# A change to a kernel

A Trainium2 kernel in Tile. Each change is traced through the code before it is run; then its result is given, and at the end why.

## The inputs

From the reference program:

~~~python
D_MODEL = 1024
BATCH = 1
SEQ = 1024
DEPTH = 1
CTX_LEN = 256
GRID_W = 64
GLA_HEADS = 4
GLA_DK = 128
GLA_DV = 256
GLA_KW = GLA_HEADS * GLA_DK
GLA_VW = GLA_HEADS * GLA_DV
GATE_RANK = 16
GATE_NORM = 16.0
CHUNK = 64
ROPE_BASE = 10000.0
POOL_WINDOWS = (2, 4, 8, 16)
POOL_GROUPS = 4
POOL_W = D_MODEL
POOL_GW = POOL_W // POOL_GROUPS
EPS = 1e-6
IN_SPLITS = (GLA_KW, GLA_KW, GLA_VW, GLA_VW, GATE_RANK, GATE_RANK, POOL_W, POOL_W, D_MODEL, D_MODEL)
D_IN = 2 * GLA_KW + 2 * GLA_VW + 2 * GATE_RANK + 2 * POOL_W + 2 * D_MODEL
kernel_name = "hybrid_gla_pool_prefix_dit"
_drawn_inputs = setup_inputs
def setup_inputs(seed: int = 0) -> dict:
    key = jax.random.key(seed)
    ks = jax.random.split(key, 24)
    f32 = jnp.float32
    nrm = lambda k, s, sc: jax.random.normal(k, s, f32) * sc
    return {
        "x": nrm(ks[0], (BATCH, SEQ, D_MODEL), 1.0),
        "c": nrm(ks[1], (BATCH, D_MODEL), 1.0),
        "ctx": nrm(ks[2], (BATCH, CTX_LEN, D_MODEL), 1.0),
        "c_ctx": nrm(ks[3], (D_MODEL,), 1.0),
        "w_mod": nrm(ks[4], (DEPTH, D_MODEL, 3 * D_MODEL), D_MODEL ** -0.5),
        "b_mod": nrm(ks[5], (DEPTH, 3 * D_MODEL), 0.01),
        "norm_g": 1.0 + nrm(ks[6], (DEPTH, D_MODEL), 0.1),
        "w_in": nrm(ks[7], (DEPTH, D_MODEL, D_IN), D_MODEL ** -0.5),
        "w_gate_up_f": nrm(ks[8], (DEPTH, GATE_RANK, GLA_KW), GATE_RANK ** -0.5),
        "b_gate_f": jax.random.uniform(ks[9], (DEPTH, GLA_KW), f32, 1.0, 5.0),
        "w_gate_up_b": nrm(ks[10], (DEPTH, GATE_RANK, GLA_KW), GATE_RANK ** -0.5),
        "b_gate_b": jax.random.uniform(ks[11], (DEPTH, GLA_KW), f32, 1.0, 5.0),
        "gla_norm_g": 1.0 + nrm(ks[12], (DEPTH, GLA_DV), 0.1),
        "w_pool": nrm(ks[13], (DEPTH, POOL_GROUPS, POOL_GW, POOL_GW), POOL_GW ** -0.5),
        "pool_scale": 1.0 + nrm(ks[14], (DEPTH, POOL_W), 0.1),
        "w_branch_a": nrm(ks[15], (DEPTH, GLA_VW, D_MODEL), GLA_VW ** -0.5),
        "w_branch_b": nrm(ks[16], (DEPTH, POOL_W, D_MODEL), POOL_W ** -0.5),
        "w_out": nrm(ks[17], (DEPTH, D_MODEL, D_MODEL), D_MODEL ** -0.5),
        "final_norm_g": 1.0 + nrm(ks[18], (D_MODEL,), 0.1),
    }
def setup_inputs(seed=0):
    import zlib
    import numpy as np
    out = dict(_drawn_inputs(seed))
    spreads = {}
    factors = {'b_mod': 4.914}
    for name, (base, spread) in spreads.items():
        noise = np.random.default_rng([zlib.crc32(name.encode()), seed]).standard_normal(out[name].shape)
        drawn = base * np.exp(spread * noise) if base else spread * noise
        out[name] = __import__('jax').numpy.asarray(drawn.astype(out[name].dtype))
    for name, factor in factors.items():
        out[name] = (out[name] * factor).astype(out[name].dtype)
    return out
~~~

## The kernel

This version passes the check below. Parts that the changes do not touch are left out, as marked.

~~~python
from contextlib import ExitStack
import numpy as np
import concourse.bass as bass
import concourse.tile as tile
from concourse import mybir
from concourse._compat import with_exitstack
F32 = mybir.dt.float32
F32R = mybir.dt.float32r
U8 = mybir.dt.uint8
AF = mybir.ActivationFunctionType
ALU = mybir.AluOpType
P = 128
D = 1024
KT = D // P
L = 1024
LC = 256
NH = 4
HALF = 512
CPH = HALF // P
INV_NORM = 1.0 / 16.0
EPS = 1e-6
LEVELS = (64, 32, 16, 8, 4, 2, 1)
WINDOWS = (2, 4, 8, 16)
PAD = 8
O_Q, O_K, O_V, O_ZA, O_LR, O_UB, O_ZB, O_GA, O_GB = 0, 512, 1024, 2048, 3072, 3104, 4128, 5152, 6176
R_C, R_CC, R_BSH, R_BSC, R_NG, R_PS, R_BF, R_BB, R_GG, N_ROWS = 0, 8, 16, 24, 32, 40, 48, 52, 56, 58
C_ID, C_ONE, C_M, C_CNT, N_CONST = 0, 128, 256, 258, 284
BUFS = dict(h=32, wr=2, wh=4, wl=4, z=2, t8=1, lr=4, s2=8, sw=2, v=8, qk=8, bx=2, A=2, kt=2, S=6, S0=4, on=1,
            tb=4, dec=4, r2=4)
BANKS = dict(pj=3, sc=2, o=1, st=1, tr=1)
@with_exitstack
def hybrid_kernel(ctx: ExitStack, tc: tile.TileContext, x, ctx_in, rows, w_mod, b_gate_row,
                  w_in, w_up_f, w_up_b, w_pool, w_a, w_b, w_out, fin_g, consts, masks, rope, out):
    nc = tc.nc
    sb = ctx.enter_context(tc.tile_pool(name="sb", bufs=1))
    ps = ctx.enter_context(tc.tile_pool(name="ps", bufs=1, space=bass.MemoryType.PSUM))
    dr = ctx.enter_context(tc.tile_pool(name="dr", bufs=1, space=bass.MemoryType.DRAM))
    n_tiles = [0]
    def T(tag, shape, dt=F32):
        n_tiles[0] += 1
        return sb.tile(shape, dt, name=f"{tag}_{n_tiles[0]}", tag=tag, bufs=BUFS[tag])
    def PT(tag):
        n_tiles[0] += 1
        return ps.tile([P, HALF], F32, name=f"p{tag}_{n_tiles[0]}", tag=tag, bufs=BANKS[tag])
    def const(name, shape, dt=F32):
        return sb.tile(shape, dt, name=name)
    def act(out, in_, func=AF.Copy, **kw):
        return nc.scalar.activation(out, in_, func, **kw)
    def tt(out, a, b, op):
        return nc.vector.tensor_tensor(out=out, in0=a, in1=b, op=op)
    def ts(out, a, s1, op0, s2=None, op1=None):
        if op1 is None:
            return nc.vector.tensor_scalar(out=out, in0=a, scalar1=s1, scalar2=None, op0=op0)
        return nc.vector.tensor_scalar(out=out, in0=a, scalar1=s1, scalar2=s2, op0=op0, op1=op1)
    def stt(out, a, s, b, op0, op1):
        return nc.vector.scalar_tensor_tensor(out=out, in0=a, scalar=s, in1=b, op0=op0, op1=op1)
    def mm(out, lhsT, rhs, start, stop):
        return nc.tensor.matmul(out, lhsT=lhsT, rhs=rhs, start=start, stop=stop)
    def load(out, in_):
        return nc.sync.dma_start(out=out, in_=in_)
    def split(hi, lo, src):
        act(hi, src)
        tt(lo, src, hi.bitcast(F32), ALU.subtract)
    def chunks(ap, n=P):
        return ap.rearrange("p (c n) -> p c n", n=n)
    cst = const("cst", [P, N_CONST])
    load(cst, consts)
    ident = cst[:, C_ID:C_ID + P]
    ones = cst[:, C_ONE:C_ONE + P]
    m_lo = cst[:, C_M:C_M + 1]
    m_sgn = cst[:, C_M + 1:C_M + 2]
    rows_sb = T("on", [N_ROWS, P])
    load(rows_sb, rows)
    cols = const("cols", [P, N_ROWS])
    pcol = PT("tr")
    nc.tensor.transpose(pcol[:, :N_ROWS], rows_sb, ident[:N_ROWS, :N_ROWS])
    silc = const("silc", [P, KT, 2])
    act(silc.rearrange("p k s -> p s k"), chunks(pcol[:, R_C:R_C + 16], KT), AF.Silu)
    act(cols, pcol[:, :N_ROWS])
    b1 = const("b1", [P, KT])
    ts(b1, cols[:, R_BSC:R_BSC + KT], 1.0, ALU.add)
    mhalf = const("mhalf", [P, 1])
    nc.vector.memset(mhalf, -0.5)
    msk = const("msk", [P, len(LEVELS), P], U8)
    pow_in = const("pow_in", [P, 10])
    rstd0 = const("rstd0", [P, 10])
    ssq = const("ssq", [P, 10, 2])
    junk = T("A", [P, HALF])
    xs = [None] * 10
    def load_x(t, tags):
        src = ctx_in[t * P:(t + 1) * P] if t < 2 else x[(t - 2) * P:(t - 1) * P]
        xs[t] = [T(tags[dh], [P, HALF]) for dh in range(2)]
        for dh in range(2):
            load(xs[t][dh], src[:, dh * HALF:(dh + 1) * HALF])
    def normalise(t):
        for dh in range(2):
            act(junk, xs[t][dh], AF.Square, accum_out=ssq[:, t, dh:dh + 1])
        tt(pow_in[:, t:t + 1], ssq[:, t, 0:1], ssq[:, t, 1:2], ALU.add)
        ts(pow_in[:, t:t + 1], pow_in[:, t:t + 1], 1.0 / D, ALU.mult, EPS, ALU.add)
        nc.gpsimd.tensor_tensor(out=rstd0[:, t:t + 1], in0=pow_in[:, t:t + 1], in1=mhalf, op=ALU.pow)
        for dh in range(2):
            ts(xs[t][dh], xs[t][dh], rstd0[:, t:t + 1], ALU.mult)
    def load_half(g):
        for t in range(4):
            load_x(2 + g * 4 + t, [("v", "qk")[g]] * 2)
        for t in range(4):
            normalise(2 + g * 4 + t)
    def low_rank_weights():
        wraw = T("wr", [P, KT, 32])
        load(wraw, w_in[:, O_LR:O_LR + 32].rearrange("(k p) n -> p k n", p=P))
        wlh, wll = T("wh", [P, KT, 32], F32R), T("wl", [P, KT, 32], F32R)
        split(wlh, wll, wraw)
        wlr = T("z", [P, KT, 2, 2, 2, 16], F32R)
        for d in range(2):
            for part, srcw in enumerate((wlh, wll)):
                for rep in range(2):
                    act(wlr[:, :, d, part, rep, :], srcw[:, :, d * 16:(d + 1) * 16].bitcast(F32))
        wup = T("wr", [P, HALF])
        for rep in range(4):
            load(wup[rep * 16:(rep + 1) * 16], w_up_f)
            load(wup[64 + rep * 16:64 + (rep + 1) * 16], w_up_b)
        wup_hi, wup_lo = T("lr", [P, HALF], F32R), T("lr", [P, HALF], F32R)
        split(wup_hi, wup_lo, wup)
        return wlr, wup_hi, wup_lo
    sA = const("sA", [P, KT, 2])
    shA = const("shA", [P, KT, 2])
    pmt = PT("o")
    sil4 = const("sil4", [P, KT, 4])
    nc.gpsimd.memset(sil4, 0.0)
    act(sil4[:, :, 0:2], silc)
    cs4 = const("cs4", [P, KT, 4], F32R)
    split(cs4[:, :, 0:2], cs4[:, :, 2:4], silc)
    for b in range(4):
        s_, half_ = b % 2, b // 2
        c0 = s_ * D + half_ * HALF
        pm = PT("st" if b % 2 else "tr")
        if b == 2:
            wlr, wup_hi, wup_lo = low_rank_weights()
            for t in range(2):
                load_x(t, ["S0", "S0"])
            for t in range(2):
                normalise(t)
        for kt in range(KT):
            w = T("h", [P, HALF])
            load(w, w_mod[kt * P:(kt + 1) * P, c0:c0 + HALF])
            if kt % 2 == 0:
                mm(pm[:4], sil4[:, kt, :], w, kt == 0, kt == KT - 1)
                continue
            hi, lo = T("wh", [P, HALF], F32R), T("wl", [P, HALF], F32R)
            split(hi, lo, w)
            mm(pm[:4], cs4[:, kt, :], hi, kt == 0, False)
            mm(pm[:4], cs4[:, kt, :], lo, False, kt == KT - 1)
        mrow = T("on", [4, HALF])
        act(mrow, pm[:4])
        for i in range(4):
            nc.tensor.transpose(pmt[:, b * 16 + i * 4:b * 16 + i * 4 + 4], mrow[:, i * P:(i + 1) * P], ident[:4, :4])
        mv = chunks(pmt[:, b * 16:b * 16 + 16], 4)
        ks = slice(half_ * 4, half_ * 4 + 4)
        col4 = lambda ap: chunks(ap, 1).to_broadcast([P, 4, 2])
        if s_ == 0:
            tt(shA[:, ks, :], mv[:, :, 2:4], col4(cols[:, R_BSH + half_ * 4:R_BSH + half_ * 4 + 4]), ALU.add)
            tt(shA[:, ks, :], shA[:, ks, :], mv[:, :, 0:2], ALU.add)
        else:
            tt(sA[:, ks, :], mv[:, :, 2:4], col4(b1[:, ks]), ALU.add)
            tt(sA[:, ks, :], sA[:, ks, :], mv[:, :, 0:2], ALU.add)
            tt(sA[:, ks, :], sA[:, ks, :], col4(cols[:, R_NG + half_ * 4:R_NG + half_ * 4 + 4]), ALU.mult)
    def modulate(kt, t0, n, c, ptag):
        pt = PT(ptag)
        for i in range(n // P):
            nc.tensor.transpose(pt[:, i * P:(i + 1) * P],
                                xs[t0 + i][kt // 4][:, (kt % 4) * P:(kt % 4 + 1) * P], ident)
        return pt[:, :n], sA[:, kt, c:c + 1], shA[:, kt, c:c + 1]
    hc = [None] * KT
    for kt in range(KT):
        if kt % 2 == 0:
            hc2 = T("s2", [P, 2, LC])
        hc[kt] = hc2[:, kt % 2, :]
        pt, sc_c, sh_c = modulate(kt, 0, LC, 1, "pj" if kt % 2 else "sc")
        act(hc[kt], pt, AF.Identity, scale=sc_c, bias=sh_c)
    hH = [[None] * KT for _ in range(2)]
    hL = [[None] * KT for _ in range(2)]
    def latent_half(g):
        for kt in range(KT):
            hH[g][kt], hL[g][kt] = T("h", [P, HALF], F32R), T("h", [P, HALF], F32R)
            pt, sc_c, sh_c = modulate(kt, 2 + g * 4, HALF, 0, "sc")
            hf = T("kt", [P, HALF])
            if kt % 2:
                act(hf, pt, AF.Identity, scale=sc_c, bias=sh_c)
                act(hH[g][kt], hf)
            else:
                act(hH[g][kt], pt, AF.Identity, scale=sc_c, bias=sh_c)
                ts(hf, pt, sc_c, ALU.mult, sh_c, ALU.add)
            tt(hL[g][kt], hf, hH[g][kt].bitcast(F32), ALU.subtract)
    def wslot(src, shape, col_scale=None):
        _, nk, n = shape
        per = HALF // n
        parts = []
        with tc.high_priority():
            raw = T("wr", shape)
            load(raw, src)
            if col_scale is not None:
                tt(raw, raw, col_scale.rearrange("p (k n) -> p k n", k=1).to_broadcast(shape), ALU.mult)
            for k0 in range(0, nk, per):
                kn = min(per, nk - k0)
                hi, lo = T("wh", [P, kn, n], F32R), T("wl", [P, kn, n], F32R)
                split(hi, lo, raw[:, k0:k0 + kn, :])
                parts += [(hi[:, i, :], lo[:, i, :]) for i in range(kn)]
        return parts
    def wcols(w, c0, n=P):
        return w[:, c0:c0 + n].rearrange("(k p) n -> p k n", p=P)
    def wquad(w, c0, col_scale=None):
        parts = []
        for kh in range(2):
            src = w[kh * HALF:(kh + 1) * HALF, c0:c0 + 256]
            parts += wslot(src.rearrange("(k p) n -> p k n", p=P), [P, 4, 256], col_scale)
        return parts
    def proj_t(w, rhs_hi, rhs_lo, n):
        pt = PT("pj")
        nk = len(w)
        for k in range(nk):
            whi, wlo = w[k]
            mm(pt[:, :n], whi, rhs_hi[k], k == 0, False)
            mm(pt[:, :n], whi, rhs_lo[k], False, False)
            mm(pt[:, :n], wlo, rhs_hi[k], False, k == nk - 1)
        return pt
    def proj_n(w, lhs_hi, lhs_lo, tok):
        pt = PT("pj")
        for k in range(KT):
            whi, wlo = w[k]
            mm(pt[:, :256], lhs_hi[k][:, tok], whi, k == 0, False)
            mm(pt[:, :256], lhs_hi[k][:, tok], wlo, False, False)
            mm(pt[:, :256], lhs_lo[k][:, tok], whi, False, k == KT - 1)
        return pt
    R = [None] * 3
    def low_rank(seg, rh, rl):
        n = LC if seg == 0 else HALF
        pt = PT("pj")
        for k in range(KT):
            wl_k = wlr[:, k].rearrange("p d a r n -> p (d a r n)")
            if seg == 0:
                mm(pt[:, :n], wl_k.bitcast(F32), rh[k], k == 0, k == KT - 1)
            else:
                mm(pt[:, :n], wl_k, rh[k], k == 0, False)
                mm(pt[:, :n], wl_k, rl[k], False, k == KT - 1)
        hi_t, t_t = T("sw", [P, HALF], F32R), T("sw", [P, HALF])
        act(hi_t[:, :n], pt[:, :n])
        act(t_t[:, :n], pt[:, :n], scale=m_lo)
        R[seg] = T("lr", [P, HALF], F32R)
        stt(R[seg][:, :n], hi_t[:, :n].bitcast(F32), m_sgn, t_t[:, :n], ALU.mult, ALU.add)
    def gate_in(pt, h, d, seg, n):
        rr = R[seg][64 * d:64 * d + 64, :n]
        for i, w in enumerate((wup_hi, wup_lo)):
            mm(pt, w[64 * d:64 * d + 64, h * P:(h + 1) * P], rr, i == 0, i == 1)
        return cols[:, R_BF + 4 * d + h:R_BF + 4 * d + h + 1]
    def scan(out, src, init):
        nc.vector.tensor_tensor_scan(out=out, data0=ones[:, :out.shape[-1]], data1=src, initial=init,
                                     op0=ALU.mult, op1=ALU.add)
    S0 = [None] * NH
    def ctx_gates():
        e = T("t8", [P, NH, 2, LC])
        xm = [T("bx", [P, 2, 2, LC]) for _ in range(2)]
        for h in range(NH):
            pt = PT("o")
            for d in range(2):
                pd = pt[:, d * LC:(d + 1) * LC]
                bcol = gate_in(pd, h, d, 0, LC)
                act(e[:, h, d, :], pd, AF.Abs, bias=bcol)
                ts(xm[h // 2][:, h % 2, d, :], pd, bcol, ALU.add, 0.0, ALU.min)
        act(e, e, AF.Exp, scale=-1.0)
        act(e, e, AF.Ln, bias=1.0)
        for h in range(NH):
            ls = xm[h // 2][:, h % 2]
            tt(ls, ls, e[:, h], ALU.subtract)
            for c in range(2):
                c0, c1 = c * P, (c + 1) * P
                scan(e[:, h, 0, c0:c1], ls[:, 0, c0:c1], e[:, h, 0, c0 - 1:c0] if c else 0.0)
            scan(e[:, h, 1, 1:P], ls[:, 1, 0:P - 1], 0.0)
            scan(e[:, h, 1, P:LC], ls[:, 1, P - 1:LC - 1], e[:, h, 1, P - 1:P])
        nc.gpsimd.memset(e[:, :, 1, 0:1], 0.0)
        return e
    def transpose_k(src, tag):
        pt = PT("tr")
        for i in range(CPH):
            nc.tensor.transpose(pt[:, i * P:(i + 1) * P], src[:, i * P:(i + 1) * P], ident)
        kT = T(tag, [P, CPH, P])
        act(kT, chunks(pt))
        return kT
    def ctx_weights(src, shape):
        n_ctx[0] += 1
        w = T("z" if n_ctx[0] % 3 == 2 else "wr", shape)
        load(w, src)
        return w
    n_ctx = [0]
    def ctx_proj(h):
        wk = ctx_weights(wcols(w_in, O_K + h * P), [P, KT, P])
        pc = PT("pj")
        for k in range(KT):
            mm(pc[:, :LC], wk[:, k, :], hc[k], k == 0, k == KT - 1)
        kc = T("s2", [P, LC])
        act(kc, pc[:, :LC])
        vc = T("S", [P, 2, 256])
        pv = chunks(PT("pj"), 256)
        wv = []
        for kh in range(2):
            src = w_in[kh * HALF:(kh + 1) * HALF, O_V + h * 256:O_V + (h + 1) * 256]
            wv.append(ctx_weights(src.rearrange("(k p) n -> p k n", p=P), [P, 4, 256]))
        for t in range(2):
            for k in range(KT):
                mm(pv[:, t, :], hc[k][:, t * P:(t + 1) * P], wv[k // 4][:, k % 4, :], k == 0, k == KT - 1)
        act(vc, pv)
        return kc, vc
    def ctx_state(h, kc, vc):
        bc, xc = e_ctx[:, h, 0, :], e_ctx[:, h, 1, :]
        kk = T("bx", [P, 2, LC])
        tt(kk[:, 0, :], bc[:, LC - 1:LC].to_broadcast([P, LC]), bc, ALU.subtract)
        act(kk[:, 0, :], kk[:, 0, :], AF.Exp, scale=INV_NORM)
        act(kk[:, 1, :], xc, AF.Exp, scale=INV_NORM)
        tt(kk, kk, kc.rearrange("p (d n) -> p d n", d=1).to_broadcast([P, 2, LC]), ALU.mult)
        kT = transpose_k(kk.rearrange("p d n -> p (d n)"), "on")
        pt = PT("st")
        for d in range(2):
            for c in range(2):
                mm(pt[:, d * 256:(d + 1) * 256], kT[:, d * 2 + c, :], vc[:, c, :], c == 0, c == 1)
        S0[h] = T("S0", [P, 2, 256])
        act(S0[h], chunks(pt, 256))
    def rope_apply(pt, hf, scale):
        q = T("qk", [P, HALF])
        act(q, pt, scale=scale)
        sw = T("sw", [P, HALF])
        for a in range(2):
            for b in range(2):
                o = a * 64 + b * 32
                i = a * 64 + (1 - b) * 32
                load(sw[o:o + 32], q[i:i + 32])
        sl = slice(hf * HALF, (hf + 1) * HALF)
        tt(q, q, cosT[:, sl], ALU.mult)
        tt(sw, sw, sinT[:, sl], ALU.mult)
        tt(q, q, sw, ALU.add)
        return q
    def head_proj(h):
        st = {"q": [None, None], "k": [None, None], "v": []}
        wv = wquad(w_in, O_V + h * 256)
        for t in range(8):
            if t % 2 == 0:
                vt = T("v", [P, 2, 256])
            pt = proj_n(wv, hH[t // CPH], hL[t // CPH], slice((t % CPH) * P, (t % CPH + 1) * P))
            act(vt[:, t % 2, :], pt[:, :256])
            st["v"].append(vt[:, t % 2, :])
        wk = wslot(wcols(w_in, O_K + h * P), [P, KT, P])
        for hf in range(2):
            st["k"][hf] = rope_apply(proj_t(wk, hH[hf], hL[hf], HALF), hf, 1.0)
        wq = wslot(wcols(w_in, O_Q + h * P), [P, KT, P])
        for hf in range(2):
            st["q"][hf] = rope_apply(proj_t(wq, hH[hf], hL[hf], HALF), hf, float(P) ** -0.5)
        return st
    def gates(h):
        e, xm, tb = [None, None], [None, None], [None, None]
        for hf in (1, 0):
            e[hf] = T("bx", [P, 2, HALF])
            xm[hf] = [T("s2", [P, HALF]) for _ in range(2)]
            for d in range(2):
                pt = PT("pj")
                bcol = gate_in(pt, h, d, hf + 1, HALF)
                act(e[hf][:, d, :], pt, AF.Abs, bias=bcol)
                ts(xm[hf][d], pt, bcol, ALU.add, 0.0, ALU.min)
        for hf in (1, 0):
            act(e[hf], e[hf], AF.Exp, scale=-1.0)
        for hf in (1, 0):
            act(e[hf], e[hf], AF.Ln, bias=1.0)
        for hf in (1, 0):
            for d in range(2):
                tt(xm[hf][d], xm[hf][d], e[hf][:, d, :], ALU.subtract)
            bt, xt = e[hf][:, 0, :], e[hf][:, 1, :]
            for c in range(CPH):
                c0, c1 = c * P, (c + 1) * P
                scan(xt[:, c0 + 1:c1], xm[hf][1][:, c0:c1 - 1], 0.0)
                scan(bt[:, c0:c1], xm[hf][0][:, c0:c1], 0.0)
            nc.gpsimd.memset(chunks(xt)[:, :, 0:1], 0.0)
            tb[hf] = T("tb", [P, CPH])
            tt(tb[hf], chunks(xt)[:, :, P - 1], chunks(xm[hf][1])[:, :, P - 1], ALU.add)
        return [t[:, 0, :] for t in e], [t[:, 1, :] for t in e], tb
    def scaled_exp(dst, src, k):
        act(dst, src, AF.Exp, scale=INV_NORM)
        tt(dst, dst, k, ALU.mult)
    def level_scores(hl, li, A, q, k, B, X):
        nb = HALF // (2 * hl)
        Bv, Xv = chunks(B, 2 * hl), chunks(X, 2 * hl)
        bm = Bv[:, :, hl - 1:hl].to_broadcast([P, nb, hl])
        xm = Xv[:, :, hl:hl + 1].to_broadcast([P, nb, hl])
        eq = T("s2", [P, HALF])
        eqv = chunks(eq, 2 * hl)
        tt(eqv[:, :, hl:], Bv[:, :, hl:], bm, ALU.subtract)
        tt(eqv[:, :, :hl], xm, Xv[:, :, :hl], ALU.subtract)
        scaled_exp(eq, eq, q)
        ek = k
        if hl > 1:
            ek = T("s2", [P, HALF])
            ekv = chunks(ek, 2 * hl)
            tt(ekv[:, :, :hl], bm, Bv[:, :, :hl], ALU.subtract)
            tt(ekv[:, :, hl:], Xv[:, :, hl:], xm, ALU.subtract)
            scaled_exp(ek, ek, k)
        pl = PT("sc")
        for c in range(CPH):
            cs = slice(c * P, (c + 1) * P)
            mm(pl[:, cs], ek[:, cs], eq[:, cs], True, True)
        nc.vector.copy_predicated(A, msk[:, li:li + 1, :].to_broadcast([P, CPH, P]), chunks(pl))
    def gla(h, st):
        q, k, v = st["q"], st["k"], st["v"]
        B, X, TB = gates(h)
        wz = [wslot(wcols(w_in, O_ZA + h * 256 + m * P), [P, KT, P]) for m in range(2)]
        ga = [T("z", [P, L + 2 * PAD]) for _ in range(2)]
        for m in range(2):
            for hf in range(2):
                act(ga[m][:, hf * HALF:(hf + 1) * HALF], proj_t(wz[m], hH[hf], hL[hf], HALF))
            act(ga[m][:, :L], ga[m][:, :L], AF.Silu)
        ST = [T("S", [P, 2, 256]) for _ in range(6)]
        slots = [t[:, i, :] for t in ST for i in range(2)]
        Sb = slots[:7] + [S0[h][:, 1, :]]
        Sf = [S0[h][:, 0, :]] + slots[7:11] + slots[:3]
        dec = [None, None]
        for hf in (1, 0):
            dec[hf] = T("dec", [P, 2, CPH])
            act(dec[hf][:, 0, :], chunks(B[hf])[:, :, P - 1], AF.Exp, scale=INV_NORM)
            act(dec[hf][:, 1, :], TB[hf], AF.Exp, scale=INV_NORM)
        for hf in (1, 0):
            kb = T("s2", [P, HALF])
            scaled_exp(kb, X[hf], k[hf])
            kT = transpose_k(kb, "kt")
            for c in range(CPH - 1, -1, -1):
# ... lines 430 to 432 left out
                if c % 2 == 1:
                    pt = chunks(PT("st"), 256)
                mm(pt[:, c % 2, :], kT[:, c, :], v[ch], True, True)
                stt(Sb[ch - 1], Sb[ch], dec[hf][:, 1, c:c + 1], pt[:, c % 2, :], ALU.mult, ALU.add)
        for hf in range(2):
            A = T("A", [P, CPH, P])
            pd = PT("sc")
            for c in range(CPH):
                cs = slice(c * P, (c + 1) * P)
                mm(pd[:, cs], k[hf][:, cs], q[hf][:, cs], True, True)
            stt(A, chunks(pd), 2.0, ident.rearrange("p (c n) -> p c n", c=1).to_broadcast([P, CPH, P]),
                ALU.mult, ALU.mult)
            for li, hl in enumerate(LEVELS):
                level_scores(hl, li, A, q[hf], k[hf], B[hf], X[hf])
# ... lines 447 to 455 left out
            for c in range(CPH):
# ... lines 457 to 459 left out
                if c % 2 == 0:
                    pt = chunks(PT("st"), 256)
                mm(pt[:, c % 2, :], kT[:, c, :], v[ch], True, True)
                stt(Sf[ch + 1], Sf[ch], dec[hf][:, 0, c:c + 1], pt[:, c % 2, :], ALU.mult, ALU.add)
            for cp in range(2):
                po = chunks(PT("o"), 256)
                on = T("on", [P, 2, 256])
                r2 = T("r2", [P, 3, 2])
                for j in range(2):
                    c = cp * 2 + j
                    ch = hf * CPH + c
                    cs = slice(c * P, (c + 1) * P)
                    mm(po[:, j, :], A[:, c, :], v[ch], True, False)
                    mm(po[:, j, :], qf[:, cs], Sf[ch], False, False)
                    mm(po[:, j, :], qb[:, cs], Sb[ch], False, True)
                    act(on[:, j, :], po[:, j, :], AF.Square, accum_out=r2[:, 0, j:j + 1])
                ts(r2[:, 1, :], r2[:, 0, :], 1.0 / 256, ALU.mult, EPS, ALU.add)
                nc.gpsimd.tensor_tensor(out=r2[:, 2, :], in0=r2[:, 1, :], in1=mhalf.to_broadcast([P, 2]), op=ALU.pow)
                for j in range(2):
                    act(on[:, j, :], po[:, j, :], scale=r2[:, 2, j:j + 1])
                ptr = PT("tr")
                for m in range(2):
                    for j in range(2):
                        nc.tensor.transpose(ptr[:, m * 256 + j * P:m * 256 + (j + 1) * P],
                                            on[:, j, m * P:(m + 1) * P], ident)
                for m in range(2):
                    ch = hf * CPH + cp * 2
                    gs = ga[m][:, ch * P:(ch + 2) * P]
                    stt(gs, ptr[:, m * 256:(m + 1) * 256], cols[:, R_GG + m:R_GG + m + 1], gs,
                        ALU.mult, ALU.mult)
        for m in range(2):
            load(ga_dram[2 * h + m], ga[m][:, :L])
    low_rank(0, hc, None)
    kv = [ctx_proj(0)]
    load_half(0)
    e_ctx = ctx_gates()
    latent_half(0)
    load_half(1)
    kv.append(ctx_proj(1))
    low_rank(1, hH[0], hL[0])
    latent_half(1)
    ctx_state(0, *kv[0])
    ctx_state(1, *kv[1])
    kv.append(ctx_proj(2))
    low_rank(2, hH[1], hL[1])
    kv.append(ctx_proj(3))
    ctx_state(2, *kv[2])
    ctx_state(3, *kv[3])
    msk_f = T("t8", [P, len(LEVELS), P])
    load(msk_f, masks)
    nc.vector.tensor_copy(msk, msk_f)
    rope_t = T("t8", [P, 2, L])
    load(rope_t, rope)
    cosT, sinT = rope_t[:, 0, :], rope_t[:, 1, :]
    ga_dram = [dr.tile([P, L], F32, name=f"ga{i}") for i in range(2 * NH)]
    st = head_proj(0)
    for h in range(NH):
        gla(h, st)
        if h + 1 < NH:
            st = head_proj(h + 1)
    def pool_gate(g):
        zb = [[None, None], [None, None]]
        for m in range(2):
            wz = wslot(wcols(w_in, O_ZB + g * 256 + m * P), [P, KT, P])
            for hf in range(2):
                zb[m][hf] = T("qk", [P, HALF])
                act(zb[m][hf], proj_t(wz, hH[hf], hL[hf], HALF), AF.Silu)
        return zb
    OPS = ("R11", "T2", "T3", "T1", "R21", "T4", "R22")
    gb_dram = [{n: dr.tile([P, HALF], F32, name=f"gb{g}_{n}") for n in OPS} for g in range(4)]
    cnt0 = [C_CNT + sum(WINDOWS[:g]) - g for g in range(4)]
    def pool_pad():
        u = T("t8", [P, 2, L + 2 * PAD])
        nc.gpsimd.memset(u[:, :, :PAD], 0.0)
        nc.gpsimd.memset(u[:, :, PAD + L:], 0.0)
        return u
    def pool_u(g):
        u = pool_pad()
        for m in range(2):
            wu = wslot(wcols(w_in, O_UB + g * 256 + m * P), [P, KT, P])
            for hf in range(2):
                act(u[:, m, PAD + hf * HALF:PAD + (hf + 1) * HALF], proj_t(wu, hH[hf], hL[hf], HALF))
        return u
    def pool_diff(g, u):
# ... lines 544 to 553 left out
        sv = s[cur][:, PAD:PAD + L]
        for c0, n, t0 in ((cnt0[g], half, 0), (cnt0[g] + half, half - 1, L - half + 1)):
            if n:
                tt(sv[:, t0:t0 + n], sv[:, t0:t0 + n], cst[:, c0:c0 + n], ALU.mult)
        stt(sv, sv, 1.0 / w, u[:, PAD:PAD + L], ALU.mult, ALU.subtract)
        res = []
        for hf in range(2):
# ... lines 561 to 576 left out
    def pool_mix(g, d, zb):
        wp = wslot(w_pool[g].rearrange("(k p) n -> p k n", p=P), [P, 2, 256])
        for m in range(2):
            kt = 2 * g + m
            wpm = [tuple(t[:, m * P:(m + 1) * P] for t in pair) for pair in wp]
            for hf in range(2):
                pt = proj_t(wpm, [d[i][hf][0] for i in range(2)], [d[i][hf][1] for i in range(2)], HALF)
                z_ = zb[m][hf]
                stt(z_, pt, cols[:, R_PS + kt:R_PS + kt + 1], z_, ALU.mult, ALU.mult)
        block_values(g, zb[0][0], zb[0][1], zb[1][1], zb[1][0])
# ... lines 587 to 602 left out
    def half(ap, hf):
        return ap[:, hf * HALF:(hf + 1) * HALF]
    def f(t):
        return t.bitcast(F32)
    def block_operands(o, val):
        def put(n, v):
            if n not in o:
                o[n] = slot2(tags[n])
                split(*o[n], v)
# ... lines 612 to 622 left out
    def operands_h(g, tags, temps):
        k0, k1 = 2 * g, 2 * g + 1
        o = {"R11": (hH[0][k0], hL[0][k0]), "R21": (hH[0][k1], hL[0][k1]), "R22": (hH[1][k1], hL[1][k1])}
        val = [T(t, [P, HALF]) for t in temps]
        for v, (hf, kt) in zip(val, ((0, k0), (1, k0), (1, k1), (0, k1))):
            tt(v, f(hH[hf][kt]), f(hL[hf][kt]), ALU.add)
        return block_operands(o, val + [tags])
    def operands_dram(src, tags):
        o = {}
        for n in OPS:
            raw = T("qk", [P, HALF])
            load(raw, src[n])
            o[n] = slot2(tags[n])
            split(*o[n], raw)
        return o
    n_pieces = [0]
    piece_tag = ["h"]
    def block_weights(w, c0):
        raw = [T("wr", [P, 4, 256]) for _ in range(2)]
        for j in range(2):
            load(raw[j], w[:, c0:c0 + 256].rearrange("(g j p) n -> j p g n", j=2, p=P)[j])
        (l11, l21), (l12, l22) = [(r[:, :, :P], r[:, :, P:]) for r in raw]
        def piece():
            n_pieces[0] += 1
            th, tl = (("wh", "wl"), ("wh", "wl"), (piece_tag[0],) * 2)[n_pieces[0] % 3]
            return T(th, [P, 4, P], F32R), T(tl, [P, 4, P], F32R)
        res = {}
        def put(n, v):
            res[n] = piece()
            split(*res[n], v)
# ... lines 653 to 665 left out
    PRODUCTS = (("L11", "R11"), ("S2", "T2"), ("S3", "T3"), ("S1", "T1"), ("L12", "R21"), ("L22", "T4"), ("S4", "R22"))
    BANK_CYCLE = ("pj", "sc", "pj", "sc", "pj")
    n_banks = [0]
    def block_product(w, c0, ops, outs, post, by_rows=False, pre=None):
        with tc.high_priority():
            wt = block_weights(w, c0)
# ... lines 672 to 674 left out
        def part(pt, i, g):
            (a_hi, a_lo), (x_hi, x_lo) = wt[PRODUCTS[i][0]], ops[g][PRODUCTS[i][1]]
            mm(pt, a_hi[:, g, :], x_hi, g == 0, False)
            mm(pt, a_hi[:, g, :], x_lo, False, False)
            mm(pt, a_lo[:, g, :], x_hi, False, g == 3)
# ... lines 680 to 715 left out
    order = (3, 2, 1, 0)
    def pool_gate_blocks(g, by_rows=False):
        outs = [[T("qk", [P, HALF]) for _ in range(2)] for _ in range(2)]
        block_product(w_in, O_ZB + g * 256, h_ops, outs,
                      lambda m, hf: act(outs[m][hf], outs[m][hf], AF.Silu), by_rows)
        return outs
    def pool_u_blocks(g, by_rows=False):
        u = pool_pad()
        outs = [[u[:, m, PAD + hf * HALF:PAD + (hf + 1) * HALF] for hf in range(2)] for m in range(2)]
        block_product(w_in, O_UB + g * 256, h_ops, outs, lambda m, hf: None, by_rows)
        return u
    def add_h_ops():
        k = len(h_ops)
        h_ops.append(operands_h(k, {n: t[k] for n, t in h_tags.items()},
                                ("A", "A", "sw", "sw") if k < 3 else ("wh", "wh", "wl", "wl")))
    def out_tiles(tag="s2"):
        return [[T(tag, [P, HALF]) for _ in range(2)] for _ in range(2)]
    sg_dram = [[dr.tile([P, L], F32, name=f"sg{i}_{m}") for m in range(KT)] for i in range(2)]
    def gate_pair(i, mp, tag="s2"):
        outs = out_tiles(tag)
        def post(m, hf):
            act(outs[m][hf], outs[m][hf], AF.Sigmoid)
            load(half(sg_dram[i][2 * mp + m], hf), outs[m][hf])
        block_product(w_in, (O_GB, O_GA)[i] + mp * 256, h_ops, outs, post)
# ... lines 740 to 755 left out
    def release_order(tags):
        return [tags[n][g] for n in OPS for g in range(4)]
    def op_tags(lists):
        return {n: [lists[g][i] for g in range(4)] for i, n in enumerate(OPS)}
# ... lines 760 to 762 left out
    mb_dram = [dr.tile([P, L], F32, name=f"mb{m}") for m in range(KT)]
# ... lines 764 to 766 left out
    def gb_operands(g):
        return operands_dram(gb_dram[g], {n: b_tags[n][g] for n in OPS})
# ... lines 769 to 776 left out
    def pool_out(mp):
        outs, sg = out_tiles(), {}
        def pre():
            for m, hf in ((1, 1), (0, 0), (1, 0), (0, 1)):
                sg[m, hf] = T("qk", [P, HALF])
                load(sg[m, hf], half(sg_dram[0][2 * mp + m], hf))
        def post(m, hf):
            tt(outs[m][hf], outs[m][hf], sg[m, hf], ALU.mult)
            load(half(mb_dram[2 * mp + m], hf), outs[m][hf])
        block_product(w_b, mp * 256, gb_ops, outs, post, mp == 0, pre)
# ... lines 787 to 793 left out
    for kt in range(KT):
        for hf in range(2):
# ... lines 796 to 805 left out
        for hf in range(2):
# ... lines 807 to 826 left out
        for hf in range(2):
# ... lines 828 to 832 left out
        for dh in range(2):
# ... lines 834 to 838 left out
    def finish(t):
        ts(yst[:, t, 1:2], yss[:, t, 3:4], 1.0 / D, ALU.mult, yst[:, t, 0:1], ALU.add)
        nc.gpsimd.tensor_tensor(out=yst[:, t, 2:3], in0=yst[:, t, 1:2], in1=mhalf, op=ALU.pow)
        for dh in range(2):
            act(y[t][dh], y[t][dh], scale=yst[:, t, 2:3])
            load(out[t * P:(t + 1) * P, dh * HALF:(dh + 1) * HALF], y[t][dh])
# ... lines 845 to 867 left out
    c0 = C_CNT
# ... lines 869 to 877 left out
        same = (i[:, None] // (2 * h)) == (i[None, :] // (2 * h))
# ... lines 879 to 892 left out
def kernel(**inputs):
    import concourse.bacc as bacc
    from concourse.bass_utils import run_bass_kernel_spmd
    def get(name):
        return np.ascontiguousarray(inputs[name])
# ... lines 898 to 911 left out
    args = [nc.dram_tensor(n, a.shape, mybir.dt.from_np(a.dtype), kind="ExternalInput").ap()
            for n, a in arrays.items()]
    args.append(nc.dram_tensor("out", (L, D), F32, kind="ExternalOutput").ap())
# ... lines 915 to 919 left out
~~~

## The check

Each version is built for the chip and then run in the instruction-level simulator with its race detector on. The run must end, and the outputs must be finite and agree with the reference within bounds. A version can fail by a data race, a semaphore race, a deadlock, NaN or inf, wrong values, a read of memory that it has not written, or a refusal by the build. The simulator fills memory that was never written with NaN and refuses most reads of bytes that still belong to an earlier tile. Tile gives a tile its slot at its first write; tiles of one tag take their slots in the order in which the code first writes them, while other ready work may be reordered; a deadlock over slots is found when the kernel is built.

## Change 1, to the kernel above

~~~diff
--- before.py
+++ after.py
@@ -1,4 +1,4 @@
-from contextlib import ExitStack
+from contextlib import ExitStack, nullcontext
 import numpy as np
 import concourse.bass as bass
 import concourse.tile as tile
@@ -87,9 +87,11 @@
     ssq = const("ssq", [P, 10, 2])
     junk = T("A", [P, HALF])
     xs = [None] * 10
-    def load_x(t, tags):
+    def load_x(t):
+        tag = "S0" if t < 2 else "v" if t < 6 else "qk"
+        loaded.append(t)
         src = ctx_in[t * P:(t + 1) * P] if t < 2 else x[(t - 2) * P:(t - 1) * P]
-        xs[t] = [T(tags[dh], [P, HALF]) for dh in range(2)]
+        xs[t] = [T(tag, [P, HALF]) for dh in range(2)]
         for dh in range(2):
             load(xs[t][dh], src[:, dh * HALF:(dh + 1) * HALF])
     def normalise(t):
@@ -100,11 +102,6 @@
         nc.gpsimd.tensor_tensor(out=rstd0[:, t:t + 1], in0=pow_in[:, t:t + 1], in1=mhalf, op=ALU.pow)
         for dh in range(2):
             ts(xs[t][dh], xs[t][dh], rstd0[:, t:t + 1], ALU.mult)
-    def load_half(g):
-        for t in range(4):
-            load_x(2 + g * 4 + t, [("v", "qk")[g]] * 2)
-        for t in range(4):
-            normalise(2 + g * 4 + t)
     def low_rank_weights():
         wraw = T("wr", [P, KT, 32])
         load(wraw, w_in[:, O_LR:O_LR + 32].rearrange("(k p) n -> p k n", p=P))
@@ -130,19 +127,20 @@
     act(sil4[:, :, 0:2], silc)
     cs4 = const("cs4", [P, KT, 4], F32R)
     split(cs4[:, :, 0:2], cs4[:, :, 2:4], silc)
+    token_tiles = [2, 3, 4, 5, 6, 7, 8, 9, 0, 1]
+    loaded = []
     for b in range(4):
         s_, half_ = b % 2, b // 2
         c0 = s_ * D + half_ * HALF
         pm = PT("st" if b % 2 else "tr")
-        if b == 2:
+        if b == 1:
             wlr, wup_hi, wup_lo = low_rank_weights()
-            for t in range(2):
-                load_x(t, ["S0", "S0"])
-            for t in range(2):
-                normalise(t)
         for kt in range(KT):
             w = T("h", [P, HALF])
             load(w, w_mod[kt * P:(kt + 1) * P, c0:c0 + HALF])
+            if kt % 2 == 1 and token_tiles and b * KT + kt > 0:
+                load_x(token_tiles.pop(0))
+                normalise(loaded[-1])
             if kt % 2 == 0:
                 mm(pm[:4], sil4[:, kt, :], w, kt == 0, kt == KT - 1)
                 continue
@@ -170,32 +168,35 @@
             nc.tensor.transpose(pt[:, i * P:(i + 1) * P],
                                 xs[t0 + i][kt // 4][:, (kt % 4) * P:(kt % 4 + 1) * P], ident)
         return pt[:, :n], sA[:, kt, c:c + 1], shA[:, kt, c:c + 1]
-    hc = [None] * KT
-    for kt in range(KT):
-        if kt % 2 == 0:
-            hc2 = T("s2", [P, 2, LC])
-        hc[kt] = hc2[:, kt % 2, :]
-        pt, sc_c, sh_c = modulate(kt, 0, LC, 1, "pj" if kt % 2 else "sc")
-        act(hc[kt], pt, AF.Identity, scale=sc_c, bias=sh_c)
     hH = [[None] * KT for _ in range(2)]
     hL = [[None] * KT for _ in range(2)]
+    def split_rows(kt, t0, n, c, hi, lo):
+        pt, sc_c, sh_c = modulate(kt, t0, n, c, "sc")
+        hf = T("kt", [P, n])
+        if kt % 2:
+            act(hf, pt, AF.Identity, scale=sc_c, bias=sh_c)
+            act(hi, hf)
+        else:
+            act(hi, pt, AF.Identity, scale=sc_c, bias=sh_c)
+            ts(hf, pt, sc_c, ALU.mult, sh_c, ALU.add)
+        tt(lo, hf, hi.bitcast(F32), ALU.subtract)
     def latent_half(g):
         for kt in range(KT):
             hH[g][kt], hL[g][kt] = T("h", [P, HALF], F32R), T("h", [P, HALF], F32R)
-            pt, sc_c, sh_c = modulate(kt, 2 + g * 4, HALF, 0, "sc")
-            hf = T("kt", [P, HALF])
-            if kt % 2:
-                act(hf, pt, AF.Identity, scale=sc_c, bias=sh_c)
-                act(hH[g][kt], hf)
-            else:
-                act(hH[g][kt], pt, AF.Identity, scale=sc_c, bias=sh_c)
-                ts(hf, pt, sc_c, ALU.mult, sh_c, ALU.add)
-            tt(hL[g][kt], hf, hH[g][kt].bitcast(F32), ALU.subtract)
+            split_rows(kt, 2 + g * 4, HALF, 0, hH[g][kt], hL[g][kt])
+    hcH, hcL = [None] * KT, [None] * KT
+    def context_rows():
+        for kt in range(KT):
+            if kt % 2 == 0:
+                hc2, lc2 = T("S", [P, 2, LC], F32R), T("v", [P, 2, LC], F32R)
+            hcH[kt], hcL[kt] = hc2[:, kt % 2, :], lc2[:, kt % 2, :]
+            split_rows(kt, 0, LC, 1, hcH[kt], hcL[kt])
+    ahead = [False]
     def wslot(src, shape, col_scale=None):
         _, nk, n = shape
         per = HALF // n
         parts = []
-        with tc.high_priority():
+        with tc.high_priority() if ahead[0] else nullcontext():
             raw = T("wr", shape)
             load(raw, src)
             if col_scale is not None:
@@ -237,11 +238,8 @@
         pt = PT("pj")
         for k in range(KT):
             wl_k = wlr[:, k].rearrange("p d a r n -> p (d a r n)")
-            if seg == 0:
-                mm(pt[:, :n], wl_k.bitcast(F32), rh[k], k == 0, k == KT - 1)
-            else:
-                mm(pt[:, :n], wl_k, rh[k], k == 0, False)
-                mm(pt[:, :n], wl_k, rl[k], False, k == KT - 1)
+            mm(pt[:, :n], wl_k, rh[k], k == 0, False)
+            mm(pt[:, :n], wl_k, rl[k], False, k == KT - 1)
         hi_t, t_t = T("sw", [P, HALF], F32R), T("sw", [P, HALF])
         act(hi_t[:, :n], pt[:, :n])
         act(t_t[:, :n], pt[:, :n], scale=m_lo)
@@ -257,27 +255,30 @@
                                      op0=ALU.mult, op1=ALU.add)
     S0 = [None] * NH
     def ctx_gates():
-        e = T("t8", [P, NH, 2, LC])
+        e = [T("z", [P, 2, 2, LC]) for _ in range(2)]
         xm = [T("bx", [P, 2, 2, LC]) for _ in range(2)]
         for h in range(NH):
             pt = PT("o")
             for d in range(2):
                 pd = pt[:, d * LC:(d + 1) * LC]
                 bcol = gate_in(pd, h, d, 0, LC)
-                act(e[:, h, d, :], pd, AF.Abs, bias=bcol)
+                act(e[h // 2][:, h % 2, d, :], pd, AF.Abs, bias=bcol)
                 ts(xm[h // 2][:, h % 2, d, :], pd, bcol, ALU.add, 0.0, ALU.min)
-        act(e, e, AF.Exp, scale=-1.0)
-        act(e, e, AF.Ln, bias=1.0)
+        for t in e:
+            act(t, t, AF.Exp, scale=-1.0)
+        for t in e:
+            act(t, t, AF.Ln, bias=1.0)
         for h in range(NH):
-            ls = xm[h // 2][:, h % 2]
-            tt(ls, ls, e[:, h], ALU.subtract)
+            ls, eh = xm[h // 2][:, h % 2], e[h // 2][:, h % 2]
+            tt(ls, ls, eh, ALU.subtract)
             for c in range(2):
                 c0, c1 = c * P, (c + 1) * P
-                scan(e[:, h, 0, c0:c1], ls[:, 0, c0:c1], e[:, h, 0, c0 - 1:c0] if c else 0.0)
-            scan(e[:, h, 1, 1:P], ls[:, 1, 0:P - 1], 0.0)
-            scan(e[:, h, 1, P:LC], ls[:, 1, P - 1:LC - 1], e[:, h, 1, P - 1:P])
-        nc.gpsimd.memset(e[:, :, 1, 0:1], 0.0)
-        return e
+                scan(eh[:, 0, c0:c1], ls[:, 0, c0:c1], eh[:, 0, c0 - 1:c0] if c else 0.0)
+            scan(eh[:, 1, 1:P], ls[:, 1, 0:P - 1], 0.0)
+            scan(eh[:, 1, P:LC], ls[:, 1, P - 1:LC - 1], eh[:, 1, P - 1:P])
+        for t in e:
+            nc.gpsimd.memset(t[:, :, 1, 0:1], 0.0)
+        return [e[h // 2][:, h % 2] for h in range(NH)]
     def transpose_k(src, tag):
         pt = PT("tr")
         for i in range(CPH):
@@ -285,33 +286,22 @@
         kT = T(tag, [P, CPH, P])
         act(kT, chunks(pt))
         return kT
-    def ctx_weights(src, shape):
-        n_ctx[0] += 1
-        w = T("z" if n_ctx[0] % 3 == 2 else "wr", shape)
-        load(w, src)
-        return w
-    n_ctx = [0]
-    def ctx_proj(h):
-        wk = ctx_weights(wcols(w_in, O_K + h * P), [P, KT, P])
-        pc = PT("pj")
-        for k in range(KT):
-            mm(pc[:, :LC], wk[:, k, :], hc[k], k == 0, k == KT - 1)
+    def ctx_k(wk):
         kc = T("s2", [P, LC])
-        act(kc, pc[:, :LC])
+        act(kc, proj_t(wk, hcH, hcL, LC)[:, :LC])
+        return kc
+    def ctx_v(wv):
         vc = T("S", [P, 2, 256])
-        pv = chunks(PT("pj"), 256)
-        wv = []
-        for kh in range(2):
-            src = w_in[kh * HALF:(kh + 1) * HALF, O_V + h * 256:O_V + (h + 1) * 256]
-            wv.append(ctx_weights(src.rearrange("(k p) n -> p k n", p=P), [P, 4, 256]))
         for t in range(2):
-            for k in range(KT):
-                mm(pv[:, t, :], hc[k][:, t * P:(t + 1) * P], wv[k // 4][:, k % 4, :], k == 0, k == KT - 1)
-        act(vc, pv)
-        return kc, vc
+            act(vc[:, t, :], proj_n(wv, hcH, hcL, slice(t * P, (t + 1) * P))[:, :256])
+        return vc
+    def weights_k(h):
+        return wslot(wcols(w_in, O_K + h * P), [P, KT, P])
+    def weights_v(h):
+        return wquad(w_in, O_V + h * 256)
     def ctx_state(h, kc, vc):
-        bc, xc = e_ctx[:, h, 0, :], e_ctx[:, h, 1, :]
-        kk = T("bx", [P, 2, LC])
+        bc, xc = e_ctx[h][:, 0, :], e_ctx[h][:, 1, :]
+        kk = T("kt", [P, 2, LC])
         tt(kk[:, 0, :], bc[:, LC - 1:LC].to_broadcast([P, LC]), bc, ALU.subtract)
         act(kk[:, 0, :], kk[:, 0, :], AF.Exp, scale=INV_NORM)
         act(kk[:, 1, :], xc, AF.Exp, scale=INV_NORM)
@@ -337,21 +327,31 @@
         tt(sw, sw, sinT[:, sl], ALU.mult)
         tt(q, q, sw, ALU.add)
         return q
-    def head_proj(h):
-        st = {"q": [None, None], "k": [None, None], "v": []}
-        wv = wquad(w_in, O_V + h * 256)
+    def head_v(h, st):
+        wv = weights_v(h)
         for t in range(8):
             if t % 2 == 0:
                 vt = T("v", [P, 2, 256])
             pt = proj_n(wv, hH[t // CPH], hL[t // CPH], slice((t % CPH) * P, (t % CPH + 1) * P))
             act(vt[:, t % 2, :], pt[:, :256])
             st["v"].append(vt[:, t % 2, :])
-        wk = wslot(wcols(w_in, O_K + h * P), [P, KT, P])
+        return wv
+    def head_k(h, st):
+        wk = weights_k(h)
         for hf in range(2):
             st["k"][hf] = rope_apply(proj_t(wk, hH[hf], hL[hf], HALF), hf, 1.0)
+        return wk
+    def head_q(h, st):
         wq = wslot(wcols(w_in, O_Q + h * P), [P, KT, P])
         for hf in range(2):
             st["q"][hf] = rope_apply(proj_t(wq, hH[hf], hL[hf], HALF), hf, float(P) ** -0.5)
+    def new_head():
+        return {"q": [None, None], "k": [None, None], "v": []}
+    def head_proj(h):
+        st = new_head()
+        head_v(h, st)
+        head_k(h, st)
+        head_q(h, st)
         return st
     def gates(h):
         e, xm, tb = [None, None], [None, None], [None, None]
@@ -404,9 +404,9 @@
             cs = slice(c * P, (c + 1) * P)
             mm(pl[:, cs], ek[:, cs], eq[:, cs], True, True)
         nc.vector.copy_predicated(A, msk[:, li:li + 1, :].to_broadcast([P, CPH, P]), chunks(pl))
-    def gla(h, st):
+    def gla(h, st, decays):
         q, k, v = st["q"], st["k"], st["v"]
-        B, X, TB = gates(h)
+        B, X, TB = decays
         wz = [wslot(wcols(w_in, O_ZA + h * 256 + m * P), [P, KT, P]) for m in range(2)]
         ga = [T("z", [P, L + 2 * PAD]) for _ in range(2)]
         for m in range(2):
@@ -489,34 +489,35 @@
                         ALU.mult, ALU.mult)
         for m in range(2):
             load(ga_dram[2 * h + m], ga[m][:, :L])
-    low_rank(0, hc, None)
-    kv = [ctx_proj(0)]
-    load_half(0)
-    e_ctx = ctx_gates()
     latent_half(0)
-    load_half(1)
-    kv.append(ctx_proj(1))
     low_rank(1, hH[0], hL[0])
     latent_half(1)
-    ctx_state(0, *kv[0])
-    ctx_state(1, *kv[1])
-    kv.append(ctx_proj(2))
     low_rank(2, hH[1], hL[1])
-    kv.append(ctx_proj(3))
-    ctx_state(2, *kv[2])
-    ctx_state(3, *kv[3])
-    msk_f = T("t8", [P, len(LEVELS), P])
+    msk_f = T("bx", [P, len(LEVELS), P])
     load(msk_f, masks)
     nc.vector.tensor_copy(msk, msk_f)
     rope_t = T("t8", [P, 2, L])
     load(rope_t, rope)
     cosT, sinT = rope_t[:, 0, :], rope_t[:, 1, :]
+    st = new_head()
+    wk = head_k(0, st)
+    context_rows()
+    low_rank(0, hcH, hcL)
+    kc = ctx_k(wk)
+    e_ctx = ctx_gates()
+    head_q(0, st)
+    decays = gates(0)
+    wv = head_v(0, st)
+    ctx_state(0, kc, ctx_v(wv))
+    ahead[0] = True
+    for h in range(1, NH):
+        ctx_state(h, ctx_k(weights_k(h)), ctx_v(weights_v(h)))
     ga_dram = [dr.tile([P, L], F32, name=f"ga{i}") for i in range(2 * NH)]
-    st = head_proj(0)
     for h in range(NH):
-        gla(h, st)
+        gla(h, st, decays)
         if h + 1 < NH:
             st = head_proj(h + 1)
+            decays = gates(h + 1)
     def pool_gate(g):
         zb = [[None, None], [None, None]]
         for m in range(2):
~~~

### Trace

1. Hunks in order.
 - Import: `nullcontext` added.
 - `load_x(t)`: picks tag `S0`, `v` or `qk` from `t`, appends to `loaded`. `load_half` removed.
 - Modulation loop: `low_rank_weights()` moves from b == 2 to b == 1; one token tile is loaded and normalised at each odd `kt`.
 - Context rows: fp32 `hc` in `s2` becomes `hcH` in `S` and `hcL` in `v` through `split_rows` (bank tag `sc`, temporary `kt`).
 - `wslot`: high priority only when `ahead[0]`.
 - `low_rank`: segment 0 also uses the hi/lo split.
 - `ctx_gates`: `e` becomes two `z` tiles instead of one `t8`.
 - `ctx_k`/`ctx_v`/`ctx_state`: weights shared with the head; `kk` moves from `bx` to `kt`.
 - Head projection split into `head_v`, `head_k`, `head_q`; `gla` takes `decays`.
 - Main order: `low_rank` now runs for segments 1, 2, 0; `msk_f` moves to `bx`; `gates(0)` precedes the context states, later `gates(h + 1)` follow `head_proj(h + 1)`. `BUFS` is in no hunk.

2. Token loads. `loaded = []` stands before the loop and `load_x` is called only inside it, so the closure finds the name. At b = 0, kt = 1, `b * KT + kt` is 1, and tile 2 goes to `v`; kt = 3, 5, 7 give tiles 3, 4, 5. b = 1 gives 6 to 9 in `qk`; b = 2, kt = 1 and 3 give 0 and 1 in `S0`. That is 8 `v`, 8 `qk`, 4 `S0` tiles, equal to 8, 8, 4 slots. `normalise(loaded[-1])` reads the tile just loaded. All ten are written before `modulate` reads them.

3. Tag `h`: 32 `w_mod` tiles, then 16 hi and 16 lo tiles of the two halves. Each `w` is finished with inside the loop, so the 32 slots return before or as `latent_half` needs them. Closed.

4. `context_rows`: four `S` tiles and four `v` tiles of 2 x 256 x 4 = 2048 bytes. The eight `v` slots held tiles 2 to 5, last read by the transposes of `latent_half(0)`, earlier in the code. Then `head_v(0)` takes four more: 4 + 4 = 8. `S` has 6: four for `hcH`, two for `vc` of heads 0 and 1; `vc` of head 2 takes the slot freed by `ctx_state(0)`. Both fit.
 Operands: `hi` is F32R written by ScalarE from PSUM, `lo` is F32R written by VectorE with one PSUM input at most. `hcH` is written before `low_rank(0, ...)` reads it.

5. Tag `z` has 2 slots: `wlr`, then `e[0]`, `e[1]`. Could `e[1]` wait on `wlr` for ever? The last reader of `wlr` is the matmul loop of `low_rank(0, hcH, hcL)`, which precedes `ctx_gates` and does not read `e`. The slot would come back once `low_rank(0)` has run its matmuls. The later `ga` tiles wait on `ctx_state(1)` and `ctx_state(3)`, before `gla(0)` in code. Sizes: `e` is 2 x 2 x 256 x 4 = 4096 bytes, below `ga` at 1040 x 4 = 4160. `t8` keeps the pool pad of 8320 bytes as its maximum; `bx` keeps 4096 against `msk_f` at 3584. No growth.

6. Weight slots `wh`/`wl`, 4 each. `head_k(0)` holds two pairs of slots in `wk` until `ctx_k(wk)`, which comes before `head_q(0)`. What is in between? `context_rows` and `low_rank(0)` take no `wh`. `wv` fills four and is last read by `ctx_v(wv)`, before `weights_k(1)`. Closed, provided those context steps can run.

7. Tag `lr`, `lr=4`. Its tiles up to `R[0]`, in the order of first writing:
 - `wup_hi`, `wup_lo` in `low_rank_weights`: slots 1 and 2;
 - `R[1]` from `low_rank(1, hH[0], hL[0])`: slot 3;
 - `R[2]` from `low_rank(2, hH[1], hL[1])`: slot 4;
 - `R[0]` from `low_rank(0, hcH, hcL)`: a fifth tile.
 Each is its own `T("lr", ...)`. In the old order `R[0]` came third, and its last reader `ctx_gates` stood before `low_rank(2)`, so the fifth tile `R[2]` could take its slot.

8. Which of the four can be released before `R[0]` is written? `gate_in` reads `R[seg][64 * d:64 * d + 64, :n]` and both `wup_hi` and `wup_lo`. `gates(h)` calls it with `hf + 1`, so segments 1 and 2, for h = 0 to 3. All four tiles have their last readers in `gates(3)`: h = 3, d = 0 and 1, hf = 1 and 0. Hence the write `stt(R[seg][:, :n], ...)` for seg 0 needs `gates(3)` to be finished with at least one of them.

9. Could the scheduler run the `gates` calls ahead of `R[0]`, since other ready work may be reordered? `gates(h)` begins with `e[hf] = T("bx", [P, 2, HALF])`. The `bx` order is `msk_f`, `xm[0]` and `xm[1]` of `ctx_gates`, then two tiles of `gates(0)`, and so on to `gates(3)`. Tiles of one tag are first written in code order, so the first `act(e[hf][:, d, :], pt, AF.Abs, bias=bcol)` of `gates(0)` must follow the first write of `xm[1]`. That write is `ts(xm[h // 2][...], pd, bcol, ...)`, where `pd` is the product of `gate_in(pd, h, d, 0, LC)`, which reads `R[0]`.
 The cycle closes: `R[0]` waits for a slot from `gates(3)`; `gates(3)` waits in `bx` behind `ctx_gates`; `ctx_gates` reads `R[0]`.

10. Is there a second route out? `gates(1)` also takes `s2` tiles behind those of `gla(0)`, and `gla(0)` reads `S0[0]`, made from `e_ctx`; that tightens the same cycle. The left-out lines of `gla` could only add `lr` tiles or readers, later in code; they cannot end the reads in `gates(3)`. A larger `BUFS["lr"]` would break the cycle, but that line is untouched.

11. Remaining places. `nullcontext()` is a valid context. `gates(0)` comes before `head_v` but needs only `R` and `wup`. `rope_t` and `msk` are written before `head_k(0)` and `gla(0)` use them. `kk` of 2048 bytes fits `kt`, and `scan` on `eh` views keeps one row per partition. In this kernel PSUM use is ordered by Tile. None fails ahead of step 9.

12. Weighing: the slot cycle on `lr` holds on every schedule, since five tiles live at once cannot fit four slots and the release depends on the tile that waits. The build's slot allocation is expected to find that deadlock before anything is simulated; the other new accesses close.

Verdict before the run: it deadlocks (chance of passing: 3 in 100).

### Result

The version deadlocked.

~~~text
DeadlockException: Deadlock detected!
Tile t8_973_5481 (needed by I-5482, InstMemset from kernel.py::534) is waiting for a slot of tag 't8' of pool 'sb' (bufs=1); all of that tag's slots are held by t8_177_668.
Tile lr_216_835 (needed by I-836, InstTensorScalarPtr from kernel.py::56) is waiting for a slot of tag 'lr' of pool 'sb' (bufs=4); all of that tag's slots are held by lr_139_552, lr_175_663, lr_37_213, lr_38_214.
Tile sw_234_967 (needed by I-968, InstDMACopy from kernel.py::60) is waiting for a slot of tag 'sw' of pool 'sb' (bufs=2); all of that tag's slots are held by sw_214_831, sw_215_832.
Tile wh_281_1372 (needed by I-1374, InstActivation from kernel.py::48) is waiting for a slot of tag 'wh' of pool 'sb' (bufs=4); all of that tag's slots are held by wh_251_1068, wh_253_1072, wh_256_1078, wh_258_1082.
Tile ppj_247_1031 (needed by I-1032, InstMatmult from kernel.py::58) is waiting for a slot of tag 'pj' of pool 'ps' (bufs=3); all of that tag's slots are held by ppj_241_1013, ppj_242_1018, ppj_246_1026.
Tile wr_292_1417 (needed by I-1418, InstDMACopy from kernel.py::60) is waiting for a slot of tag 'wr' of pool 'sb' (bufs=2); all of that tag's slots are held by wr_280_1370, wr_287_1407.
If the tiles on a line above must be live at the same time, raise bufs= for their tag or give some of them another tag.
  line 916, in kernel: with tile.TileContext(nc) as tc:
~~~

## Trying a fix

Steps 7 to 9 found this fault. `lr_216_835` is `R[0]`; `lr_37_213`, `lr_38_214`, `lr_139_552` and `lr_175_663` are `wup_hi`, `wup_lo`, `R[1]` and `R[2]`. `R[0]` needs a short-lived slot elsewhere; `qk` has the size and the room without growing SBUF, unlike a fifth `lr`.

~~~diff
--- before.py
+++ after.py
@@ -244,5 +244,5 @@
         act(hi_t[:, :n], pt[:, :n])
         act(t_t[:, :n], pt[:, :n], scale=m_lo)
-        R[seg] = T("lr", [P, HALF], F32R)
+        R[seg] = T("lr" if seg else "qk", [P, HALF], F32R)
         stt(R[seg][:, :n], hi_t[:, :n].bitcast(F32), m_sgn, t_t[:, :n], ALU.mult, ALU.add)
     def gate_in(pt, h, d, seg, n):
~~~

Tag `lr` then holds exactly four of the five tiles in step 7. In `qk` the token tiles are released by `latent_half(1)`; two keys of head 0, `R[0]` and two queries need five of eight slots. `ctx_gates` releases `R[0]` before head 1 needs its four, so that peak stays eight. Tile sizes are unchanged. The risk is a second slot cycle in the moved context work or in left-out lines; the counts at printed places close, so a pass is likely. Chance of passing: 86 in 100.

The patched version passed the check.

The run confirms that moving `R[0]` out of `lr` ends the build deadlock and that the moved context work closes too; the patched version was not run on a chip. It cures the fault and keeps the new call order. It gives up some freedom: the `qk` tiles of `head_q(0)` are first written after `R[0]`. A fifth `lr` slot, space permitting, is another place to mend, not tried here.

## Why change 1 failed

The rule that decides is that a tag's tiles share its `bufs` slots, which the message and the code state. A tile beyond that count needs an earlier one whose last reader does not depend on it.

In the passing kernel `low_rank(0, hc, None)` came first and `ctx_gates()`, the last reader of `R[0]`, stood before `low_rank(2, ...)`, so a slot came free for the fifth tile.

On a chip. The build stops while the instructions are being ordered, so no program exists and nothing reaches a chip.

The trace in hindsight. The forecast was right, by the real cause, and the patched version bears it out: with `R[0]` alone moved to `qk`, the check passes. Steps 7 to 9 decided it.
Step 1 is false in "at each odd `kt`": there are 16 odd trips and only the first ten load a tile. Its "weights shared with the head" holds for head 0 alone: for heads 1 to 3 the context loop loads its own by `weights_k(h)` and `weights_v(h)`, and `head_proj` loads them again. Step 4 is false in "written by ScalarE from PSUM" for odd `kt`: there `act(hi, hf)` reads the SBUF tile `hf`. Step 11 is false in "needs only `R` and `wup`": `gates(0)` also reads `cols` and needs `bx`, `s2`, `pj` and `tb` slots, as step 9 itself uses for `bx`.
Step 10 speaks of left-out `gla` lines, without resting the finding on them. The first result bears on step 6's proviso: by the count of tile names the four `wh` holders are those of `wv`, so `ctx_v(wv)` did not finish and `wh` stalled too. That stall followed from the `lr` cycle, for it went with it, and no `wh` line was changed.

To carry over. When a change reorders calls that write tiles of one tag, or adds or moves such tiles, list those tiles in order with their last readers. For each tile beyond `bufs`, check that at least one tile holding a slot can be released by readers that do not need that very tile, directly or through another tag's queue.
